# A change to a kernel

A Trainium2 kernel in raw Bass. Each change is traced through the code before it is run; then its result is given, and at the end why.

## The inputs

From the reference program:

~~~python
D_MODEL = 1024
BATCH = 1
SEQ = 256
DEPTH = 1
HEAD_DIM = 64
N_MOBA_HEADS = 6
N_DIL_HEADS = 6
N_MEM_HEADS = 4
N_MEM = 256
MOBA_BLOCK = 256
MOBA_TOPK = 3
MOBA_QCHUNK = 128
DIL_PATTERNS = ((128, 1), (512, 4), (2048, 16))
DIL_BLOCK = 128
D_FF = 2816
CONV_WIDTH = 3
ROPE_THETA = 10000.0
EPS = 1e-6
N_BRANCHES = 3
MOBA_W = N_MOBA_HEADS * HEAD_DIM
DIL_W = N_DIL_HEADS * HEAD_DIM
MEM_W = N_MEM_HEADS * HEAD_DIM
IN_COLS = 3 * MOBA_W + 3 * DIL_W + MEM_W + N_BRANCHES * D_MODEL
DEPTH_2 = 2
D_MIX = D_MODEL
ATT_HEADS = 8
ATT_HD = 64
D_ATT = ATT_HEADS * ATT_HD
D_CONV = 256
CONV_GROUPS = 4
CONV_K = 31
D_RNN = 256
RNN_BLOCKS = 4
RNN_BD = D_RNN // RNN_BLOCKS
RNN_CONV_K = 4
RG_C = 8.0
Q_BLOCK = 128
Q0, Q1 = 0, D_ATT
K0, K1 = Q1, Q1 + D_ATT
V0, V1 = K1, K1 + D_ATT
F0, F1 = V1, V1 + ATT_HEADS
C0, C1 = F1, F1 + 2 * D_CONV
R0, R1 = C1, C1 + D_RNN
G0, G1 = R1, R1 + D_RNN
N_IN = G1
PEER_HEADS = 8
N_KEYS = 128
N_EXPERTS = N_KEYS * N_KEYS
D_KEY = 256
TOPK = 16
def setup_inputs(seed=0):
    out = dict(first_inputs(seed))
    for name, value in second_inputs(seed + 1).items():
        if name != "x":
            out[name + "_2"] = value
    return out
def setup_inputs(seed=0):
    import zlib
    import numpy as np
    out = dict(_drawn_inputs(seed))
    spreads = {}
    factors = {'mix_norm_g': 4.765,
     'mem_norm_g': 8.0,
     'moba_q_norm_g': 8.0,
     'moba_k_norm_g': 8.0,
     'dil_q_norm_g': 8.0,
     'dil_k_norm_g': 8.0,
     'mem_q_norm_g': 8.0,
     'mem_k_norm_g': 8.0,
     'ffn_norm_g': 2.737,
     'ffn_conv_b': 4.315,
     'norm1_g_2': 5.037,
     'conv_dw_b_2': 32.623,
     'conv_ln_g_2': 53.928,
     'conv_ln_b_2': 58.96,
     'rg_conv_b_2': 3.269,
     'rg_b_r_2': 39.494,
     'rg_b_i_2': 34.232,
     'norm2_g_2': 39.928,
     'final_g_2': 35.173}
    for name, (base, spread) in spreads.items():
        noise = np.random.default_rng([zlib.crc32(name.encode()), seed]).standard_normal(out[name].shape)
        drawn = base * np.exp(spread * noise) if base else spread * noise
        out[name] = __import__('jax').numpy.asarray(drawn.astype(out[name].dtype))
    for name, factor in factors.items():
        out[name] = (out[name] * factor).astype(out[name].dtype)
    return out
~~~

## The kernel

This version passes the check below. Parts that the changes do not touch are left out, as marked.

~~~python
from contextlib import ExitStack
import numpy as np
import concourse.bass as bass
from concourse import mybir
ALU = mybir.AluOpType
ACT = mybir.ActivationFunctionType
AX = mybir.AxisListType.X
F32 = mybir.dt.float32
I32 = mybir.dt.int32
U32 = mybir.dt.uint32
P = 128
EPS = 1e-6
# ... lines 13 to 20 left out
NRING, NLATE = 6, 3
# ... lines 22 to 29 left out
HEADS = ((0, 12), (12, 24), (24, None))
B_HEAD, B_N2, B_FIN, B_END = 0, 384, 384 + 2048, 384 + 3072
S_QKV, S_GATE, S_MEM, S_BRANCH, S_OUT, S_UP, S_DOWN, S_MIX, S_END = 0, 10, 22, 24, 30, 34, 56, 67, 111
ORDER = [(0, 0), (0, 1), (1, 0), (1, 1)]
class Name:
    def __init__(self, key):
        self.key = key
# ... lines 37 to 46 left out
    def up(self, name, *key):
        if self.by_name:
            return self.name(name, *key)
        n = self.counts[name] = self.counts.get(name, 0) + 1
        assert self.values.setdefault((name, key), n) == n, (name, key)
        return self.sem(name), 1
    def at(self, name, *key):
        if self.by_name:
            return self.name(name, *key)
        return self.sem(name), self.values.get((name, key), 1)
# ... lines 57 to 59 left out
    def up(self):
        self.n += 1
        return self.sem, 1
    def now(self):
        return self.sem, self.n
# ... lines 65 to 67 left out
    def wait_ge(self, sem, value):
        if isinstance(sem, Name):
            self.eng.wait_ge(sem, value)
        elif self.seen.get(id(sem), 0) < value:
            self.eng.wait_ge(sem, value)
            self.seen[id(sem)] = value
# ... lines 74 to 90 left out
    def wait_ge(self, sem, value):
        if isinstance(sem, Name):
            self.way.append(("wait", sem.key))
        return self
    def then_inc(self, sem, value):
        if isinstance(sem, Name):
            self.way.append(("signal", sem.key))
        return self
    def matmul(self, out, lhsT, rhs, **k):
        return self.run(max(0.24, 0.03 + 0.00176 * wide(rhs)) * (0.75 if lhsT.shape[0] <= 64 else 1.0))
    def transpose(self, out, src, ident):
        return self.run(0.16)
    def activation(self, out, src, func, **k):
        own = func not in (ACT.Copy, ACT.Identity, ACT.Square)
        return self.run(0.22 + 0.00073 * wide(src) + 0.19 * ("accum_out" in k), (ACT.Exp if func == ACT.Tanh else func) if own else None)
# ... lines 106 to 117 left out
        self.bank, self.S, self.T, self.O = order, S, T, O
        self.scr, self.hT, self.tmp = scr, hT, tmp
# ... lines 120 to 145 left out
def program(nc, T, out):
    ctx = ExitStack()
    with ctx:
# ... lines 149 to 151 left out
        up, at = sig.up, sig.at
# ... lines 153 to 169 left out
        scr = sb("scr", 2816)
        keep = sb("keep", 2630)
        mixs = sb("mixs", 1024)
        tmp = sb("tmp", 3072)
        junk = sb("junk", 1024)
# ... lines 175 to 181 left out
        def bank(i):
            return psum[:, 512 * i:512 * i + 512]
# ... lines 184 to 194 left out
        kk4 = kk[:, :].rearrange("p (a h n) -> p a h n", a=2, h=8)
# ... lines 196 to 206 left out
        row_y = [osb[:, 1024 * t:1024 * t + 1024] for t in range(2)]
        top = sm[:, 0:256].rearrange("p (a h k) -> p a h k", a=2, h=8)
        topi = smi[:, 0:256].rearrange("p (a h k) -> p a h k", a=2, h=8)
        topf = junk[:, 0:256].rearrange("p (a h k) -> p a h k", a=2, h=8)
        best = sm[:, 256:384].rearrange("p (h k) -> p h k", h=8)
        besti = smi[:, 256:384].rearrange("p (h k) -> p h k", h=8)
        hilo = smi[:, 384:512]
        hf = junk[:, 256:512].rearrange("p (a h k) -> p a h k", a=2, h=8)
# ... lines 215 to 222 left out
        def pair(i):
# ... lines 224 to 229 left out
            at_ = (less[0] + i - 7) % NRING
# ... lines 231 to 235 left out
        def four(b):
            return bank(b).rearrange("p (b t) -> p b t", b=4)
# ... lines 238 to 248 left out
        room = {
            "B0": Room(range(8), (0, 6), (2,), (4,), scr, hT, tmp),
            "M00": Room((0, 1, 2, 3, 0, 1, 2, 3), (0,), (2,), (3,), arena[:, 0:2816], arena[:, 3072:5120], arena[:, 5120:8192]),
            "B1": Room((4, 5, 6, 7, 4, 5, 6, 7), (4,), (6,), (7,), scr, hT, tmp),
        }
        for m in ("M01", "M10", "M11"):
            room[m] = Room((4, 5, 1, 3, 4, 5, 6, 7), (4, 6), (1,), (3,), scr, hT, tmp)
        BEFORE = {"B0": (None, None), "M00": (0, None), "B1": (0, None), "M01": (1, "M00"), "M10": (1, "M01"), "M11": (1, "M10")}
        def places(s, t):
            raw = room[s].scr[:, 0:1792]
            return [(0, 768, raw[:, 0:768]), (768, 384, v1[:, t, 0:384]), (1152, 768, raw[:, 768:1536]),
                    (1920, 384, v1[:, t, 384:768]), (2304, 256, raw[:, 1536:1792])]
        def pieces(s, t, c):
            for first, width, to in places(s, t):
                a0, a1 = max(first, 512 * c), min(first + width, 512 * c + 512)
                if a0 < a1:
                    yield to[:, a0 - first:a1 - first], slice(a0 - 512 * c, a1 - 512 * c)
        def segments(s, t):
            raw = room[s].scr
# ... lines 268 to 278 left out
        def qT1(s):
            return room[s].scr[:, 1792:2816].rearrange("p (b t) -> p b t", b=8)
        def hT_tile(s):
            return room[s].hT[:, 0:1024].rearrange("p (k t) -> p k t", k=8)
        def hT_edge(s):
            return room[s].hT[:, 0:1040].rearrange("p (k t) -> p k t", k=8)
# ... lines 285 to 295 left out
        def mixer_units(s, t):
            scr_, nk = room[s].scr, 128 * (t + 1)
            qT = scr_[:, 1024:1536].rearrange("p (b t) -> p b t", b=4)
            Lh = scr_[0:104, 1536:2048].rearrange("p (h t) -> p h t", h=4)
# ... lines 300 to 306 left out
            nk = u.nk
            s3 = psum[:, 512 * n:512 * n + 1024].rearrange("p (h k) -> p h k", h=2)[:, :, 0:nk]
            return (s3, sm_.rearrange("p (h k) -> p h k", h=2)[:, :, 0:nk], e_.rearrange("p (h k) -> p h k", h=2)[:, :, 0:nk])
# ... lines 310 to 315 stand in the diff
            return n in vector_pairs
        def diags_of(n):
            return diags(on_tensor.get(n, 0) % 4)
        plan, gathers, takes, consumed = {e: [] for e in ENGINES}, [], [], {}
        ways, paced = {}, {}
        def measure(stage, meter):
            found = {}
            for s in STAGES:
                found[s], r = [], None
                while r != "end":
# ... lines 326 to 328 left out
                    for key in list(consumed.values())[known:]:
                        last = [way for way in found[s] if ("signal", key) in way][-1]
                        last.append(("used", key))
            consumed.clear()
            return found
        def make_plan():
# ... lines 335 to 344 left out
                    us = [sum(w[1] for w in way if w[0] == "run") for way in ways[e][s]]
                    left_of[e, s] = [sum(us[i:]) for i in range(len(us) + 1)]
# ... lines 347 to 354 stand in the diff
                asleep.discard("DMA")
            def load_slabs():
# ... lines 357 to 378 left out
            def ready(keys):
                return max((seen[k] for k in keys), default=0.0) if all(k in seen for k in keys) else None
            def step_ready(e, s):
                keys = []
                for what, *arg in ways[e][s][at_step[e, s]]:
                    if what == "run":
                        break
                    if what == "wait":
                        keys.append(arg[0])
                    if what == "take":
                        load_slabs()
                        keys.append(("slab", taken[0]))
                return ready(keys)
            def late():
# ... lines 393 to 395 left out
                left = sum(left_of[e, s][at_step[e, s]] for s in (("B1", "M01"), ("M01", "Q01", "M10"), ("M10", "Q10", "M11"))[tile] for e in ENGINES)
                return (128 * tile + 128 - counts["dot"]) * T_PACE < left
            def wish(e, s, i):
                if s == "Q00":
                    tile = ORDER.index((int(s[1]), int(s[2])))
                    routed = sum(1 for hh in range(4) if ("routed", *ORDER[tile], hh) in seen)
                    return 0.9 if len(gathers) > 128 * tile + 32 * routed - T_AHEAD else 1.5
                if e == "PE" and s == "M00" and at_step["PE", "B1"] < T_HEAD:
                    return 1.3
                return 1 + 0.01 * i
            def choices(e, now):
                full = sum(1 for n in landed if landed[n] <= now)
                tight = full >= sum(1 for key in slots.values() if key in seen or key[0] == "taken") - T_KEEP
                first = 0 if tight and not late() else 2
# ... lines 410 to 416 left out
                if e == "DVE":
                    n = counts["dot"]
                    if n < len(gathers):
                        l, t = ORDER[n // 128]
                        yield ready([("landed", n), ("xn", l, t)]), first, ("dot", n)
                if e == "ACT":
                    n = counts["weigh"]
                    if n < len(gathers):
                        keys = [("dot", n), ("gated", *ORDER[n // 128], n % 128 // 32)]
                        yield ready(keys), first, ("weigh", n)
                if e in waiting and waiting[e]:
# ... lines 428 to 434 stand in the diff
                        keys = [("weight", n)] if kind == "down" else [("down_mm", n)]
                        yield ready(keys), first + 0.1 if kind == "down" else -1, (kind, n)
# ... lines 437 to 459 left out
                        way += [("wait", ("down_mm", m)) for m in tensor[-4:-3]]
# ... lines 461 to 555 left out
        def tensor_program(pe, measured=False):
            w = Waits(pe)
            bank_free = {i: None for i in range(8)}
            def wait_bank(b):
                if bank_free[b] is not None:
                    w.wait_ge(*bank_free[b])
# ... lines 562 to 590 left out
            def feature_tile(s, b, hT_, name, *key):
                for i in range(4):
                    if i % 2 == 0:
                        weights, n = take(s)
                        wk = blocks_of(weights, 8, 256)
                    if i == 0:
                        wait_bank(b)
                    for k in range(8):
                        ins = pe.matmul(bank(b)[:, 128 * i:128 * i + 128], wk[:, k, 128 * (i % 2):128 * (i % 2) + 128], hT_[:, k, :],
                                        start=(k == 0), stop=(k == 7))
                    if i == 1:
                        ins.then_inc(*up("half", name, *key))
                        consumed[n] = ("half", name, *key)
                    if i == 3:
                        ins.then_inc(*up(name, *key))
                        consumed[n] = (name, *key)
                    yield 1
# ... lines 608 to 670 left out
            def begin(s):
# ... lines 672 to 674 left out
                if m is not None:
                    w.wait_ge(*at("gated", int(m[1]), int(m[2]), 3))
                    w.wait_ge(*at("qp", m, 3))
            def block(t):
                s = "B%d" % t
                r = room[s]
                b_, scr_, hTt, hTe = r.bank, r.scr, hT_tile(s), hT_edge(s)
# ... lines 682 to 735 left out
                yield from turn_tile(s, scr_[:, 0:1024], b_[6:8], "turned_a", at("att_out", s, 2), "o")
                for br, (kb, k0) in enumerate(((3, 0), (3, 3), (2, 6))):
                    if t:
                        for h in range(2):
                            yield from token_tile(s, b_[h], hTt, "gates", t, 2 * br + h)
                            bank_free[b_[h]] = at("gates_out", t, 2 * br + h)
                    for h in range(2):
# ... lines 743 to 753 left out
                        bank_free[b] = at("branch_out", t, br, h)
                        yield
                yield from turn_tile(s, scr_[:, 0:1024], b_[6:8], "turned_a", at("merged", t, 1), "m")
                w.wait_ge(*at("turned_a", s, "m", 1))
                for c in range(2):
                    yield from token_tile(s, b_[c], hTt, "wout", s, c)
                    bank_free[b_[c]] = at("wout_x", s, c)
# ... lines 761 to 763 left out
                yield from turn_tile(s, scr_[:, 1024:2048], b_[6:8], "turned_v", at("scaled", s, "f"), "f")
                w.wait_ge(*at("turned_v", s, "f", 1))
                for f in range(22):
# ... lines 767 to 778 left out
                    bank_free[b] = at("ffn_conv", t, f, 1)
# ... lines 780 to 794 left out
                for h in range(2):
                    bank_free[b_[6 + h]] = at("ffn_x", t, h)
            def first_gates():
                b_, hTt = room["B0"].bank, hT_tile("B0")
                w.wait_ge(*at("turned_v", "B0", "h", 1))
                for c in range(6):
                    after = at("gates_out", 0, c - 2) if c > 1 else at("mem_out", 1, 1) if c else at("turned_v", "B0", "h", 1)
                    yield from token_tile("G0", (b_[5], b_[3])[c % 2], hTt, "gates", 0, c, after=after)
# ... lines 803 to 812 stand in the diff
                yield
                yield from turn_tile(s, scr_[:, 0:1024], b_[6:8], "turned_v", at("scaled", s, "h"), "h")
                w.wait_ge(*at("turned_v", s, "h", 1))
                b = b_[0]
                yield from feature_tile(s, b, hTt, "conv_in", s)
                bank_free[b] = at("ypad", s)
                b = b_[1]
                yield from feature_tile(s, b, hTt, "rnn_in", s)
                bank_free[b] = at("xpad", s)
# ... lines 822 to 824 left out
                for k in range(8):
                    ins = pe.matmul(bank(b)[0:104, 0:128], wf3[:, k, :], hTt[:, k, :], start=(k == 0), stop=(k == 7))
                ins.then_inc(*up("forget", s))
                bank_free[b] = at("forget_out", s)
                yield
                yield from feature_tile(s, b_[0], hTt, "q", s)
                bank_free[b_[0]] = at("q_out", s)
                yield from feature_tile(s, b_[1], hTt, "k", s)
                bank_free[b_[1]] = at("k_out", s)
# ... lines 834 to 842 left out
                bank_free[b] = at("ln_var", s)
                yield
                yield from token_tile(s, b_[2], hTt, "v", s)
                bank_free[b_[2]] = at("v_out", s)
# ... lines 847 to 852 left out
                for i in range(4):
                    ins = pe.transpose(bank(b)[:, 128 * i:128 * i + 128], scr_[:, 128 * i:128 * i + 128], ident)
                ins.then_inc(*up("o_turn", s))
                bank_free[b] = at("o_out", s)
# ... lines 857 to 860 left out
                for c in range(2):
                    b = b_[6 + c]
                    yield from token_tile(s, b, mixT, "wout", s, c)
                    bank_free[b] = at("wout_x", s, c)
                    yield
                yield
                yield
# ... lines 868 to 889 stand in the diff
                w.wait_ge(*at("rnn_ri", s, 3))
                w.wait_ge(*at("yc", s, 1))
# ... lines 892 to 901 left out
            def down(n):
# ... lines 903 to 912 left out
                if k == 127:
                    for h in range(2):
                        bank_free[ADD[h]] = at("peer_x", n // 128, h)
# ... lines 916 to 930 left out
        def scalar_program(act, measured=False):
# ... lines 932 to 946 left out
            def turn_tile(s, key, banks, dst):
                for h in range(2):
                    if dst is not None:
                        w.wait_ge(*at("turn", s, key, h))
                        act.activation(dst[:, 4 * h:4 * h + 4, :], four(banks[h]), ACT.Copy).then_inc(*up("turned_a", s, key, h))
                    yield
                yield
            def attention(s, t, units, *free):
                r = room[s]
                for i in range(len(units) + 2):
# ... lines 957 to 973 left out
                    if 1 <= i <= len(units):
# ... lines 975 to 979 left out
                        act.activation(r.tmps[4 + j % 2][:, 0:256 * nb], bank(r.T[j % len(r.T)])[:, 0:256 * nb],
                                       ACT.Copy).then_inc(*up("att_p", s, j))
# ... lines 982 to 984 left out
            def begin(s):
                t, m = BEFORE[s]
                if t is not None:
# ... lines 988 to 994 stand in the diff
                    w.wait_ge(*at("angle", a))
                    act.activation(ang[:, a], ang[:, a], ACT.Sin).then_inc(*up("sine", a))
            def block(t):
                s = "B%d" % t
                r = room[s]
                b_, scr_, hTt = r.bank, r.scr, hT_tile(s)
                begin(s)
                yield from rms_tile(s, scr_[:, 0:1024], "h", (sig.sem("l_x%d" % t), 16))
# ... lines 1003 to 1007 left out
                def head_roots(g):
                    first, last = HEADS[g][0], HEADS[g][1] or (36 if t == 0 else 28)
                    root(s, "heads%d" % g, sm[:, 920 + first:920 + last])
                for c in range(5):
# ... lines 1012 to 1022 left out
                    for i, (d, of) in enumerate(pieces(s, t, c)):
                        act.activation(d, bank(b_[c % 2])[:, of], ACT.Copy, scale=sm[:, 641 + 3 * t:642 + 3 * t]).then_inc(*up("qkv_out", t, c, i))
# ... lines 1025 to 1028 left out
                if t == 0:
                    for u in range(2):
                        yield from turn_tile(s, "m%d" % u, b_[6:8], None)
                    for u in range(2):
# ... lines 1033 to 1035 left out
                        act.activation(mem_k[:, u, :], b[:, 0:256], ACT.Copy, scale=sm[:, 10 + u:11 + u]).then_inc(*up("mem_out", u, 0))
                        act.activation(v1[:, u, 768:1024], b[:, 256:512], ACT.Copy, scale=sm[:, 10 + u:11 + u]).then_inc(*up("mem_out", u, 1))
                        yield
                def heads():
                    head_roots(2)
                    yield
                    for i, (blocks, dst) in enumerate(query_key_groups(s, t)):
                        n = len(blocks)
                        w.wait_ge(*at("qk_turn", t, i))
                        act.activation(dst, bank(b_[i % 2])[:, 0:128 * n].rearrange("p (b t) -> p b t", b=n),
                                       ACT.Copy).then_inc(*up("qk_out", t, i))
                        yield
                    if t == 0:
                        w.wait_ge(*at("qk_turn", t, 4))
                        act.activation(k1T[:, 6:8, :].rearrange("p b t -> p (b t)"), bank(b_[0]), ACT.Copy).then_inc(*up("qk_out", t, 4))
# ... lines 1051 to 1090 left out
            def first_gates():
                b_ = room["B0"].bank
# ... lines 1093 to 1098 left out
            def mixer(l, t):
# ... lines 1100 to 1102 left out
                r = room[s]
                b_, scr_, tmp_, hTt = r.bank, r.scr, r.tmp, hT_tile(s)
                qT = scr_[:, 1024:1536].rearrange("p (b t) -> p b t", b=4)
                fa, fe = scr_[0:104, 2176:2304], scr_[0:104, 2304:2432]
                mixT = r.hT[:, 1024:2048].rearrange("p (k t) -> p k t", k=8)
                qp = tmp_[:, 0:2048].rearrange("p (b t) -> p b t", b=16)
                begin(s)
                yield from rms_tile(s, scr_[:, 0:1024], "h", at("ffn_x", t, 1) if l == 0 else at("peer_x", t, 1))
# ... lines 1111 to 1125 left out
                act.activation(qT, four(b_[0]), ACT.Copy).then_inc(*up("q_out", s))
                yield
                w.wait_ge(*at("k", s))
                act.activation(kT[:, :, tok], four(b_[1]), ACT.Copy).then_inc(*up("k_out", s))
                yield
                w.wait_ge(*at("v", s))
                act.activation(v23[:, t, :], bank(b_[2]), ACT.Copy).then_inc(*up("v_out", s))
# ... lines 1133 to 1135 left out
                act.activation(mixT[:, 0:4, :], four(b_[0]), ACT.Copy).then_inc(*up("o_out", s))
# ... lines 1137 to 1142 left out
                yield from rms_tile(s, row_y[t], "x", *before)
                yield
                yield from turn_tile(s, "x", b_[6:8], hTt)
                for c in range(4):
                    for _ in range(4):
# ... lines 1148 to 1154 stand in the diff
                yield from route(l, t, 0)
            def route(l, t, hh):
                s = "M%d%d" % (l, t)
                gt = gate[t][:, 32 * hh:32 * hh + 32]
                w.wait_ge(*at("gate_diff", s, hh))
                act.activation(gt, gt, ACT.Exp).then_inc(*up("gate_exp", s, hh))
                yield
            def rest(l, t):
                for hh in range(1, 4):
                    yield from route(l, t, hh)
            def recurrence(l, t):
                s = "M%d%d" % (l, t)
                lv = V_L + L_END * l
                nl, ii, aa, tt = (row_y[t][:, 256 * i:256 * i + 256] for i in range(4))
# ... lines 1169 to 1173 left out
                for g in range(2):
                    for bl in range(2):
                        c = lv + (L_BR, L_BI)[g] + bl
                        cols_ = slice(256 * g + 128 * bl, 256 * g + 128 * bl + 128)
                        act.activation(row_y[t][:, cols_], bank(room[s].bank[3])[:, cols_], ACT.Sigmoid,
# ... lines 1179 to 1186 left out
            def convolution(l, t):
                s = "M%d%d" % (l, t)
                lv = V_L + L_END * l
                mixT = room[s].hT[:, 1024:2048].rearrange("p (k t) -> p k t", k=8)
                root(s, "ln", junk[:, 256:384])
# ... lines 1192 to 1197 left out
            def weigh(n):
# ... lines 1199 to 1204 left out
                act.activation(wn, wn, ACT.Copy, scale=gate[t][:, k:k + 1]).then_inc(*up("weight", n))
# ... lines 1206 to 1211 left out
                act.activation(diags_of(n), ident, ACT.Copy, scale=wn).then_inc(*up("diag", n))
            def finish(t):
                s = "F%d" % t
                yield from rms_tile(s, row_y[t], "y", at("peer_x", 2 + t, 1), at("dot", 256 + 128 * t + 127))
# ... lines 1216 to 1228 left out
        def vector_program(v, measured=False):
            w = Waits(v)
            own = Steps(sig.sem("v_step"))
# ... lines 1232 to 1253 left out
            def turn_tile(s, key, gain, banks, dst):
                for h in range(2):
                    if gain is not None:
                        g_ = gain[:, 4 * h:4 * h + 4].unsqueeze(2).to_broadcast([P, 4, 128])
                        w.wait_ge(*at("turn", s, key, h))
                        w.wait_ge(sig.sem("l_v"), 16)
                        v.tensor_tensor(dst[:, 4 * h:4 * h + 4, :], four(banks[h]), g_, ALU.mult).then_inc(*up("turned_v", s, key, h))
                    yield
                yield
            def attention(s, t, units, out):
                r = room[s]
                for i in range(len(units) + 2):
# ... lines 1266 to 1295 left out
                    if i >= 2 and units[i - 2].last:
# ... lines 1297 to 1308 left out
                        v.tensor_tensor(y3, o3, dd.unsqueeze(2).to_broadcast([P, n, 64]), ALU.mult).then_inc(*up("att_out", s, u.n))
                    if i >= 2:
                        yield
            def begin(s):
                t, m = BEFORE[s]
                if t is not None:
# ... lines 1315 to 1321 stand in the diff
                w.wait_ge(*own.now())
                v.reciprocal(z, z).then_inc(*own.up())
                w.wait_ge(*own.now())
# ... lines 1325 to 1334 left out
            def rotary():
                ang = junk[:, 0:128].rearrange("p (a t f) -> p a t f", a=2, t=2)
                kf = junk[:, 128:256].rearrange("p (a t f) -> p a t f", a=2, t=2)
# ... lines 1338 to 1370 left out
            def block(t):
                s = "B%d" % t
                r = room[s]
                b_, scr_, hTt, hTe = r.bank, r.scr, hT_tile(s), hT_edge(s)
                merged, xs2 = scr_[:, 0:1024], scr_[:, 1024:2048]
                act = scr_[:, 0:2816].rearrange("p (f t) -> p f t", f=22)
# ... lines 1377 to 1379 left out
                yield from turn_tile(s, "h", vecs[:, V_MIX:V_MIX + 8], b_[6:8], hTt)
                segs = segments(s, t)
                nh = 36 if t == 0 else 28
                sq = [r.tmp[:, 384 * i:384 * i + 384] for i in range(8)]
                squared = {}
                def sums(g, *after):
                    first, last = HEADS[g][0], HEADS[g][1] or nh
                    hs, hy, ht = (sm[:, 880 + 40 * i + first:880 + 40 * i + last] for i in range(3))
                    for i, (u, v3, n, place, gain) in enumerate(segs):
# ... lines 1389 to 1397 left out
                        v.tensor_reduce(hs[:, place - first:place - first + n], q3, AX, ALU.add).then_inc(*own.up())
# ... lines 1399 to 1404 left out
                def norms(g):
                    first, last = HEADS[g][0], HEADS[g][1] or nh
# ... lines 1407 to 1456 left out
                def heads():
# ... lines 1458 to 1462 left out
                    yield from attention(s, t, block_units(s, t), scr_)
# ... lines 1464 to 1506 left out
                for f in range(22):
                    b, u = bank(b_[f % 4]), r.tmp[:, 256 * (f % 4):256 * (f % 4) + 256]
# ... lines 1509 to 1524 left out
                w.wait_ge(*at("ffn_down", t, 10))
                for h in range(2):
# ... lines 1527 to 1533 stand in the diff
                def top16(found, name, *key):
                    rr_ = []
                    for _, _, src in found:
                        rr_.append(rests[turns[0] % 4][:, 0:src.shape[-1]])
                        turns[0] += 1
                    firsts = []
                    for val, _, src in found:
                        v.max(val[:, 0:8], src).then_inc(*own.up())
                        firsts.append(own.now())
                    for (val, idx, src), done in zip(found, firsts):
                        w.wait_ge(*done)
                        v.max_index(idx[:, 0:8], val[:, 0:8], src).then_inc(*own.up())
                    w.wait_ge(*own.now())
                    for i, ((val, _, src), rest) in enumerate(zip(found, rr_)):
                        v.match_replace(rest, val[:, 0:8], src, -3e38).then_inc(*up(name, *key, i))
                    firsts = []
                    for i, ((val, _, src), rest) in enumerate(zip(found, rr_)):
                        w.wait_ge(*at(name, *key, i))
                        v.max(val[:, 8:16], rest).then_inc(*own.up())
                        firsts.append(own.now())
                    for (val, idx, src), rest, done in zip(found, rr_, firsts):
                        w.wait_ge(*done)
# ... lines 1556 to 1589 stand in the diff
                    yield
                    w.wait_ge(*own.now())
                    v.tensor_tensor(oh, oh, topf[:, a, hs_].unsqueeze(2).to_broadcast([P, 2, 16, 16]), ALU.mult).then_inc(*own.up())
                    yield
                    w.wait_ge(*own.now())
# ... lines 1595 to 1601 stand in the diff
                v.tensor_tensor(eidx[:, cols_], e1, e2, ALU.add).then_inc(*up("routed", l, t, hh))
                gt = gate[t][:, 32 * hh:32 * hh + 32]
                g3 = gt.rearrange("p (h k) -> p h k", h=2)
                gs = sm[:, 720 + 2 * hh:722 + 2 * hh]
                v.tensor_tensor(g3, best[:, hs_], best[:, hs_, 0:1].to_broadcast([P, 2, 16]), ALU.subtract).then_inc(*up("gate_diff", s, hh))
                yield
                w.wait_ge(*at("gate_exp", s, hh))
# ... lines 1609 to 1612 left out
                v.tensor_tensor(g3, g3, gs.unsqueeze(2).to_broadcast([P, 2, 16]), ALU.mult).then_inc(*up("gated", l, t, hh))
                yield
            def rest(l, t):
                w.wait_ge(*at("gated", l, t, 0))
                for hh in range(1, 4):
                    yield from route(l, t, hh)
            def mixer(l, t):
# ... lines 1620 to 1623 left out
                r = room[s]
                b_, scr_, tmp_, hTt = r.bank, r.scr, r.tmp, hT_tile(s)
                xs = scr_[:, 0:1024]
                Lh = scr_[0:104, 1536:2048].rearrange("p (h t) -> p h t", h=4)
                fz, fa, fe, f1, f2, f3 = (scr_[0:104, 2048 + 128 * i:2176 + 128 * i] for i in range(6))
# ... lines 1629 to 1634 left out
                yield from turn_tile(s, "h", vecs[:, V_N1 + 8 * l:V_N1 + 8 * l + 8], b_[6:8], hTt)
# ... lines 1636 to 1682 left out
                v.scalar_tensor_tensor(fz, fz, 0.0, f3, ALU.min, ALU.subtract).then_inc(*own.up())
# ... lines 1684 to 1696 left out
                yield from attention(s, t, mixer_units(s, t), scr_)
# ... lines 1698 to 1704 left out
                xn = row_y[t]
# ... lines 1706 to 1710 left out
                yield from turn_tile(s, "x", None, b_[6:8], None)
                for _ in range(16):
                    yield 1
# ... lines 1714 to 1720 stand in the diff
                i, c = slot_of.get(n, 0), 128 * t + k
                w.wait_ge(sig.sem("row%d" % i), landed_at.get(n, 16))
                w.wait_ge(*at("xn", l, t))
                row = pair(i)[:, 0:1024]
                v.tensor_tensor_reduce(out=row, in0=row, in1=row_y[t], scale=1.0, scalar=0.0, op0=ALU.mult, op1=ALU.add,
                                       accum_out=hid[:, c:c + 1]).then_inc(*up("dot", n))
            def down(n):
# ... lines 1728 to 1730 left out
                if last[0] // 128 == n // 128:
                    w.wait_ge(*at("accumulate", last[0]))
                v.scalar_tensor_tensor(x3[:, t, :], pair(slot_of.get(n, 0))[:, 1024:2048], wexp[:, c:c + 1], x3[:, t, :], ALU.mult,
                                       ALU.add).then_inc(*up("accumulate", n))
                last[0] = n
            def close(n):
                t = ORDER[n // 128][1]
                w.wait_ge(*at("down_mm", n))
                if last[0] // 128 == n // 128:
                    w.wait_ge(*at("accumulate", last[0]))
                for h in range(2):
                    add_to_x(t, h, ADD[h], "peer_x", n // 128, h)
            def recurrence(l, t):
                s = "M%d%d" % (l, t)
                l0, l1, l2, l3, l4 = (sm[:, 700 + 2 * i:702 + 2 * i] for i in range(5))
                nl, ii, aa, tt = (row_y[t][:, 256 * i:256 * i + 256] for i in range(4))
                dd = junk[:, 768:1024]
                mixT = room[s].hT[:, 1024:2048].rearrange("p (k t) -> p k t", k=8)
# ... lines 1749 to 1781 left out
            def convolution(l, t):
# ... lines 1783 to 1803 left out
                b = bank(room[s].bank[3])[:, 0:128]
                mean, var, rr, r2 = (junk[:, 128 * i:128 * i + 128] for i in range(4))
                sq3 = junk[:, 512:768]
# ... lines 1807 to 1809 left out
                v.tensor_tensor(b2(yc), b2(yc), mean.unsqueeze(1).to_broadcast([P, 2, 128]), ALU.subtract).then_inc(*own.up())
# ... lines 1811 to 1820 left out
                v.tensor_tensor(b2(yc), b2(yc), rr.unsqueeze(1).to_broadcast([P, 2, 128]), ALU.mult).then_inc(*up("ln_out", s))
                yield
            def finish(t):
                s, y = "F%d" % t, row_y[t]
# ... lines 1825 to 1829 left out
            last = [-1]
# ... lines 1831 to 1846 left out
        def gather_program(pool):
            w = Waits(pool)
            held = {}
            for n, i in gathers:
                (l, t), k = ORDER[n // 128], n % 128
# ... lines 1852 to 1859 stand in the diff
                    w.wait_ge(*at(*consumed.get(less[0] - NRING + i - 7, ("ffn_down", 1, 10))))
                w.wait_ge(*at("routed", l, t, k // 32))
# ... lines 1862 to 1866 left out
        def load_program(sp):
            w = Waits(sp)
            count = [0]
            def slab(i, width=SLOT):
                n = count[0]
                count[0] += 1
                if n >= NRING:
                    w.wait_ge(*at(*consumed.get(before(n), ("ffn_down", 1, 10))))
# ... lines 1875 to 1881 stand in the diff
                sp.dma_start(rgw[:, :], T["rgw"][l]).then_inc(sig.sem("l_rg"), 16)
                if l:
                    w.wait_ge(*at("forget", "M01"))
# ... lines 1885 to 1888 left out
            x_in = T["x"].rearrange("(t p) d -> p t d", p=P)
            def block(t):
# ... lines 1891 to 1894 left out
                for c in range(10):
                    slab(S_QKV + c)
                    if t == 0 and c == 3:
# ... lines 1898 to 1900 left out
                        sp.dma_start(mem3, T["mem"].rearrange("(t p) d -> p t d", p=P)).then_inc(sig.sem("l_m"), 16)
# ... lines 1902 to 1949 left out
            for t in range(2):
                w.wait_ge(*at("y", t))
                sp.dma_start(o3[:, t, :], row_y[t]).then_inc(sig.sem("l_out"), 16)
# ... lines 1953 to 1991 left out
    for at, m in ((K_MC, np.where(causal, 0.0, NEG)), (K_MD, np.where(counts > 0, 0.0, NEG)), (K_CD, counts)):
# ... lines 1993 to 1997 left out
        at = 64 * (h % 2) + h
        c[at + 32, K_SEL + h // 2] = 8.0
        c[at, K_SEL + 5 + h // 2] = 1.0
    for at in (0, 64):
# ... lines 2002 to 2004 left out
def kernel(**inputs):
# ... lines 2006 to 2016 left out
        for at in (0, 32, 64, 96):
# ... lines 2018 to 2032 left out
    keys = np.stack([a["peer_k1_2"], a["peer_k2_2"]], axis=1).transpose(0, 4, 1, 2, 3).reshape(2, P, 2048)
# ... lines 2034 to 2054 left out
    up = a["w_ffn_up"][0]
# ... lines 2056 to 2086 left out
~~~

## The check

Each version is built for the chip and then run in the instruction-level simulator with its race detector on. The run must end, and the outputs must be finite and agree with the reference within bounds. A version can fail by a data race, a semaphore race, a deadlock, NaN or inf, wrong values, a read of memory that it has not written, or a refusal by the build. The simulator fills memory that was never written with NaN and refuses most reads of bytes that still belong to an earlier tile. The race detector takes semaphore waits and drains, with what follows from them, as order. Queue order serves between TensorE's matmuls and transposes, except in the row-tile case below; on another engine it does not order a compute instruction's write after an earlier compute instruction's read, whatever the distance. It also counts as data races, when nothing orders them, two engines on one PSUM bank and 32-partition quadrant, reads included; two matmuls from different row tiles of one tiling mode into one bank and quadrant; and two Pool instructions in which different Q7 cores both read or both write the same 16 partitions, the cores being counted from each operand's start partition. A wait on an engine's compute instruction covers its earlier compute instructions. Most reads of SBUF or PSUM bytes last written under another tensor's name are refused, padding included.

## Change 1, to the kernel above

~~~diff
--- before.py
+++ after.py
@@ -310,6 +310,9 @@
         def tops_of(t, i):
             mx = sm[:, 864 + 8 * t:872 + 8 * t].rearrange("p (a h) -> p a h", a=4)
             return mx[:, i % 2, :], mx[:, 2 + i % 2, :]
+        def key_bank(s, hh):
+            return room[s].bank[(0, 2, 1, 3)[hh]]
+        ARENA_FREE = (("wq", "M00", 0), ("wq", "M00", 3), ("key_scores", "M00", 3), ("key_scores", "M00", 3))
         tables = T["peer"]
         vector_pairs, on_tensor = set(), {}
         def on_vector(n):
@@ -347,8 +350,8 @@
             def signal(key, when):
                 seen[key] = when + T_HOP
                 asleep.clear()
-                if key == ("key_scores", "M00", 1, 1):
-                    for i in range(4):
+                for i in range(4):
+                    if key == ARENA_FREE[i]:
                         seen["free", i] = when + T_HOP
             def request(queue, n, when, mb):
                 queues[queue].append([n, when, mb])
@@ -428,7 +431,7 @@
                     n = waiting[e][0]
                     if e == "PE":
                         keys = [("diag", n)] + [("peer_x", n // 128 - 1, h) for h in range(2) if n >= 128 and n % 128 == 0]
-                        keys += [("top_rest", "M00", 1, a, 1) for a in range(2) if n == 0]
+                        keys += [("top_rest", "M00", hh, 1, 1) for hh in range(2) if n == 0]
                         yield ready(keys), first + 0.1, ("down", n)
                     else:
                         kind, n = n
@@ -803,10 +806,9 @@
             def mixer(l, t):
                 s = "M%d%d" % (l, t)
                 r = room[s]
-                b_, scr_, tmp_ = r.bank, r.scr, r.tmp
+                b_, scr_ = r.bank, r.scr
                 hTt = hT_tile(s)
                 mixT = r.hT[:, 1024:2048].rearrange("p (k t) -> p k t", k=8)
-                qp = tmp_[:, 0:2048].rearrange("p (b t) -> p b t", b=16)
                 begin(s)
                 yield
                 yield
@@ -868,22 +870,26 @@
                 yield
                 yield from turn_tile(s, row_y[t], b_[6:8], "turned_a", at("xn", l, t), "x")
                 w.wait_ge(*at("turned_a", s, "x", 1))
-                for c in range(4):
-                    yield from feature_tile(s, b_[c], hTt, "wq", s, c)
-                    bank_free[b_[c]] = at("qp", s, c)
-                yield
+                for c in range(5):
+                    if c < 4:
+                        b = b_[(1, 3)[c % 2]]
+                        yield from feature_tile(s, b, hTt, "wq", s, c)
+                        bank_free[b] = at("qp", s, c)
+                    if c:
+                        yield from key_scores(s, c - 1)
+            def key_scores(s, hh):
+                l, b = int(s[1]), key_bank(s, hh)
+                qp = room[s].tmp[:, 0:2048].rearrange("p (b t) -> p b t", b=16)
                 w.wait_ge(sig.sem("l_kk"), 16 * (l + 1))
-                w.wait_ge(*at("qp", s, 3))
-                for hh in range(2):
-                    for a in range(2):
-                        b = b_[2 * a + hh]
-                        wait_bank(b)
-                        for h in range(4):
-                            ins = pe.matmul(bank(b)[:, 128 * h:128 * h + 128], qp[:, 2 * (4 * hh + h) + a, :], kk4[:, a, 4 * hh + h, :],
-                                            start=True, stop=True)
-                        ins.then_inc(*up("key_scores", s, hh, a))
-                        bank_free[b] = at("top_rest", s, 2 * hh + 1, a, 1)
-                        yield
+                w.wait_ge(*at("qp", s, hh))
+                wait_bank(b)
+                for a in range(2):
+                    for h in range(2):
+                        ins = pe.matmul(bank(b)[:, 256 * a + 128 * h:256 * a + 128 * h + 128], qp[:, 2 * (2 * hh + h) + a, :],
+                                        kk4[:, a, 2 * hh + h, :], start=True, stop=True)
+                ins.then_inc(*up("key_scores", s, hh))
+                bank_free[b] = at("top_rest", s, hh, 1, 1)
+                yield
             def convolution(l, t):
                 s = "M%d%d" % (l, t)
                 sums, sq3 = bank(room[s].bank[3])[:, 0:128], junk[:, 512:768]
@@ -988,7 +994,7 @@
                     w.wait_ge(*at("ffn_x", t, 1))
                 if m is not None:
                     w.wait_ge(*at("gated", int(m[1]), int(m[2]), 3))
-                    w.wait_ge(*at("key_scores", m, 1, 1))
+                    w.wait_ge(*at("key_scores", m, 3))
             def rotary():
                 ang = junk[:, 0:128].rearrange("p (a t f) -> p a t f", a=2, t=2)
                 for a in range(2):
@@ -1148,7 +1154,7 @@
                         yield
                     w.wait_ge(*at("wq", s, c))
                     w.wait_ge(*at("att_out", s, 0))
-                    act.activation(qp[:, 4 * c:4 * c + 4, :], four(b_[c]), ACT.Copy).then_inc(*up("qp", s, c))
+                    act.activation(qp[:, 4 * c:4 * c + 4, :], four(b_[(1, 3)[c % 2]]), ACT.Copy).then_inc(*up("qp", s, c))
                 yield
                 for _ in range(4):
                     yield
@@ -1315,7 +1321,7 @@
                     w.wait_ge(*at("ffn_down", t, 10))
                     w.wait_ge(*at("ffn_x", t, 1))
                 if m is not None:
-                    w.wait_ge(*at("key_scores", m, 1, 1))
+                    w.wait_ge(*at("key_scores", m, 3))
                     w.wait_ge(*at("qp", m, 3))
             def log1p(e_, z, z2, p_):
                 v.tensor_scalar(z, e_, 2.0, None, ALU.add).then_inc(*own.up())
@@ -1527,7 +1533,7 @@
                     add_to_x(t, h, b_[6 + h], "ffn_x", t, h)
             def route(l, t, hh):
                 s = "M%d%d" % (l, t)
-                b_ = room[s].bank
+                b = bank(key_bank(s, hh))
                 spare, cand = (mixs, row_y[1]) if s == "M00" else (room[s].tmp[:, 1024:2048], room[s].tmp[:, 2048:3072])
                 rests = [spare[:, 256 * i:256 * i + 256] for i in range(4)]
                 turns = [0]
@@ -1556,34 +1562,50 @@
                         v.max_index(idx[:, 8:16], val[:, 8:16], rest).then_inc(*own.up())
                 hs_ = slice(2 * hh, 2 * hh + 2)
                 cand_ = cand[:, 512 * (hh % 2):512 * (hh % 2) + 512]
-                c4 = cand_.rearrange("p (h i j) -> p h i j", h=2, i=16)
+                c3 = cand_.rearrange("p (h n) -> p h n", h=2)
                 oh = cand_.rearrange("p (h k j) -> p h k j", h=2, k=16)
+                w.wait_ge(*at("key_scores", s, hh))
                 for a in range(2):
-                    c = 256 * (hh % 2)
-                    b = bank(b_[2 * a + hh // 2])
-                    top16([(top[:, a, 2 * hh + i, :], topi[:, a, 2 * hh + i, :], b[:, c + 128 * i:c + 128 * i + 128])
+                    top16([(top[:, a, 2 * hh + i, :], topi[:, a, 2 * hh + i, :], b[:, 256 * a + 128 * i:256 * a + 128 * i + 128])
                            for i in range(2)], "top_rest", s, hh, a)
                     yield
                     yield
                 w.wait_ge(*own.now())
                 v.tensor_copy(topf[:, :, hs_, :], topi[:, :, hs_, :]).then_inc(*own.up())
-                v.tensor_tensor(c4, top[:, 0, hs_].unsqueeze(3).to_broadcast([P, 2, 16, 16]),
-                                top[:, 1, hs_].unsqueeze(2).to_broadcast([P, 2, 16, 16]), ALU.add).then_inc(*own.up())
-                yield
-                w.wait_ge(*own.now())
-                top16([(best[:, 2 * hh + i, :], besti[:, 2 * hh + i, :], cand_[:, 256 * i:256 * i + 256]) for i in range(2)],
+                for first, last, n, at_ in ((0, 3, 16, 0), (3, 16, 4, 48)):
+                    m = last - first
+                    v.tensor_tensor(c3[:, :, at_:at_ + m * n].rearrange("p h (i j) -> p h i j", i=m),
+                                    top[:, 0, hs_, first:last].unsqueeze(3).to_broadcast([P, 2, m, n]),
+                                    top[:, 1, hs_, 0:n].unsqueeze(2).to_broadcast([P, 2, m, n]), ALU.add).then_inc(*own.up())
+                yield
+                w.wait_ge(*own.now())
+                top16([(best[:, 2 * hh + i, :], besti[:, 2 * hh + i, :], cand_[:, 256 * i:256 * i + 100]) for i in range(2)],
                       "best_rest", s, hh)
                 yield
                 yield
                 bi, hl = smi[:, 256 + 32 * hh:288 + 32 * hh], hilo[:, 32 * hh:32 * hh + 32]
+                hi, lo = (hf[:, a, hs_].rearrange("p h k -> p (h k)") for a in range(2))
+                w.wait_ge(*own.now())
+                v.tensor_scalar(hl, bi, 4, None, ALU.logical_shift_right).then_inc(*own.up())
+                w.wait_ge(*own.now())
+                v.tensor_copy(lo, hl).then_inc(*own.up())
+                w.wait_ge(*own.now())
+                v.tensor_scalar(hl, bi, 2, None, ALU.logical_shift_right).then_inc(*own.up())
+                w.wait_ge(*own.now())
+                v.tensor_copy(hi, hl).then_inc(*own.up())
+                w.wait_ge(*own.now())
+                v.scalar_tensor_tensor(hi, hi, -9.0, lo, ALU.add, ALU.max).then_inc(*own.up())
+                yield
+                e1, e2 = (junk[:, 512 + 128 * a + 32 * hh:544 + 128 * a + 32 * hh] for a in range(2))
+                w.wait_ge(*own.now())
+                v.tensor_scalar(e1, hi, 4.0, 36.0, ALU.mult, ALU.add).then_inc(*own.up())
+                w.wait_ge(*own.now())
+                v.scalar_tensor_tensor(e1, hi, 16.0, e1, ALU.mult, ALU.min).then_inc(*own.up())
+                w.wait_ge(*own.now())
+                v.tensor_copy(lo, bi).then_inc(*own.up())
+                w.wait_ge(*own.now())
+                v.tensor_tensor(lo, lo, e1, ALU.subtract).then_inc(*own.up())
                 for a in range(2):
-                    w.wait_ge(*own.now())
-                    if a == 0:
-                        v.tensor_scalar(hl, bi, 4, None, ALU.logical_shift_right).then_inc(*own.up())
-                    else:
-                        v.tensor_scalar(hl, bi, 15, None, ALU.bitwise_and).then_inc(*own.up())
-                    w.wait_ge(*own.now())
-                    v.tensor_copy(hf[:, a, hs_].rearrange("p h k -> p (h k)"), hl).then_inc(*own.up())
                     w.wait_ge(*own.now())
                     v.tensor_tensor(oh, hf[:, a, hs_].unsqueeze(3).to_broadcast([P, 2, 16, 16]),
                                     iota.unsqueeze(1).unsqueeze(1).to_broadcast([P, 2, 16, 16]), ALU.is_equal).then_inc(*own.up())
@@ -1595,7 +1617,6 @@
                     v.tensor_reduce(ef[:, a, hs_], oh, AX, ALU.add).then_inc(*up("expert", s, hh, a))
                     yield
                     w.wait_ge(*at("expert", s, hh, a))
-                e1, e2 = (junk[:, 512 + 128 * a + 32 * hh:544 + 128 * a + 32 * hh] for a in range(2))
                 cols_ = slice(128 * t + 32 * hh, 128 * t + 32 * hh + 32)
                 v.tensor_scalar(e1, e1, 128.0, float(16384 * l), ALU.mult, ALU.add).then_inc(*own.up())
                 w.wait_ge(*own.now())
@@ -1714,7 +1735,6 @@
                 yield
                 for _ in range(4):
                     yield
-                w.wait_ge(*at("key_scores", s, 1, 1))
                 yield from route(l, t, 0)
             def dot(n):
                 (l, t), k = ORDER[n // 128], n % 128
@@ -1852,8 +1872,7 @@
                 if i in held:
                     w.wait_ge(*at("accumulate" if on_vector(held[i]) else "down_mm", held[i]))
                 elif i < 4:
-                    w.wait_ge(*at("key_scores", "M00", 1, 1))
-                    w.wait_ge(*at("qp", "M00", 3))
+                    w.wait_ge(*at(*ARENA_FREE[i]))
                 elif i < 7:
                     w.wait_ge(*at("att_over", 1))
                 else:
@@ -1875,7 +1894,7 @@
                 sp.dma_start(slot(n)[:, 0:width], T["slabs"][i][:, 0:width]).then_inc(sig.sem("slab%d" % place(n)), 16)
             def small(l):
                 if l:
-                    w.wait_ge(*at("key_scores", "M01", 1, 1))
+                    w.wait_ge(*at("key_scores", "M01", 3))
                 sp.dma_start(kk[:, :], T["keys"][l]).then_inc(sig.sem("l_kk"), 16)
                 if l:
                     w.wait_ge(*at("rnn_gates", "M01"))
~~~

### Trace

1. Hunks in order.
 - `key_bank` and `ARENA_FREE` are added: a score bank per `hh`, and a release event for each of the four arena slots.
 - The planner's `signal` and the `down` key list are renamed to match.
 - Tensor `mixer`: `wq` tiles alternate between `b_[1]` and `b_[3]`, interleaved with a new `key_scores(s, hh)` that puts both `a` halves in one bank.
 - Scalar `begin` waits on `key_scores m 3`; the `qp` copy reads `b_[(1, 3)[c % 2]]`.
 - Vector `begin` is renamed. `route` waits per `hh`, uses 100 candidates in place of 256, and decodes the index anew in `hf`, `hilo` and `junk`.
 - Vector `mixer` loses its wait on `key_scores s, 1, 1`.
 - The gather waits on `ARENA_FREE[i]`; `small` waits on `key_scores M01 3`.

2. Candidates. Are 100 enough? A pair (i, j) of two sorted lists can be in the top 16 only if (i+1)(j+1) <= 16. For i = 0..2 all 16 j are kept, 48 columns at 0. For i = 3..15, j <= 3 is required, and 13*4 = 52 columns stand at 48. The total is 100, matching `cand_[:, 256 * i:256 * i + 100]`. Both adds write disjoint columns of `c3`, and the following `w.wait_ge(*own.now())` covers both. This closes.

3. Decode. `hi` = max((bi>>2) - 9, bi>>4).
 - bi = 0: max(-9, 0) = 0.
 - bi = 47: max(2, 2) = 2.
 - bi = 48: max(3, 3) = 3.
 - bi = 52: max(4, 3) = 4.
 - bi = 99: max(15, 6) = 15.
 The base is min(16hi, 4hi+36): 32 for hi 2, 48 for hi 3, 96 for hi 15. So bi = 99 gives lo = 3 and bi = 47 gives lo = 15. Values are correct and exact in fp32. Each step is preceded by a wait on `own`, including the second write of `hl` after `v.tensor_copy(lo, hl)`.

4. Does `e1` as scratch spoil `ef`? `e1` is written and consumed by `v.tensor_tensor(lo, lo, e1, ALU.subtract)` with waits between. The a = 0 reduction into `ef` comes after further waits, and `e1, e1, 128.0` is read last. The line defining `ef` is left out, but the final use of `e1` as expert numbers fits the same bytes. No fault is visible.

5. PSUM banks, M00: order (0,1,2,3,...), so score banks are 0, 2, 1, 3 and `wq` banks are 1, 3, 1, 3. Trips:
 - c = 0: wq0 in bank 1.
 - c = 1: wq1 in bank 3, scores 0 in bank 0.
 - c = 2: wq2 in bank 1 after qp 0, scores 1 in bank 2.
 - c = 3: wq3 in bank 3 after qp 1, scores 2 in bank 1 after qp 2.
 - c = 4: scores 3 in bank 3 after qp 3.
 `wait_bank` uses the latest `bank_free` each time. Release is `top_rest, s, hh, 1, 1`, the last `match_replace` that reads the bank; later reads go to `rest`. For M01 the score banks are 4, 1, 5, 3 and `wq` banks 5, 3, with the same argument. Columns 256a+128h fill 512 exactly.

6. Does `key_scores` read the right `qp`? For hh it reads indices 2*(2hh+h)+a, that is 4hh..4hh+3, and copy c = hh writes `qp[:, 4 * c:4 * c + 4, :]`. The wait `at("qp", s, hh)` suffices for the read.

7. Arena slots, 2048 columns each if the pairs lie in order (the `pair` body is left out). Slot 0 covers `scr`; slot 1 covers the end of `scr` and hT 0:1024, last read by wq 3; slots 2 and 3 cover mixT and tmp, where `qp` is last read by scores 3. `ARENA_FREE` names wq 0, wq 3, scores 3, scores 3. That agrees. `kk` reload after scores 3 of M01 covers all four, since matmuls complete in program order.

8. The removed wait. Formerly `w.wait_ge(*at("key_scores", s, 1, 1))` preceded `route(l, t, 0)`, so all of `qp` was dead when any route began. Now route 0 waits only on `key_scores s, 0`. Which bytes does route write? `spare, cand = (mixs, row_y[1]) if s == "M00" else (room[s].tmp[:, 1024:2048], room[s].tmp[:, 2048:3072])`.
 For M00 this is `mixs` and `row_y[1]`, away from `qp`.
 For M01, M10 and M11 the rests are tmp 1024:2048. `qp` is `tmp_[:, 0:2048]`, 16 blocks of 128, so blocks 8..15 are exactly tmp 1024:2048. Those are qp 2 and qp 3.

9. Trips for M01, hh = 0. With a = 0, `turns` is 0, 1, so `match_replace` writes tmp 1024:1152 and 1280:1408, `qp` blocks 8 and 10. With a = 1 it writes 1536:1664 and 1792:1920, blocks 12 and 14. The best stage writes rests 0 and 1 again, tmp 1024:1124 and 1280:1380.
 Meanwhile ScalarE writes blocks 8..11 by the copy c = 2, waiting only on `wq s, 2` and `att_out s, 0`; c = 3 writes 12..15. TensorE reads them in scores 2 and 3, waiting on `qp` and the bank.

10. Is there an order after all? The vector side waits on scores 0 and its own steps, none of which follow qp 2. TensorE issues wq2 after scores 0, and its waits are `qp` 0 for the bank and the slab; none depends on a `match_replace` of route 0. Scores 1 waits for its own bank's older reader. Could interleaved work order it? A `weigh` on ScalarE waits for a `dot` on VectorE, and that could place the first rests before qp 2 by chance. Then the best stage of route 0 would still have to follow scores 2, which reads block 8; no printed wait says so, and two more `wq` tiles of 32 matmuls lie between scores 0 and scores 3. Covering every pair in all three rooms by chance is improbable. The Trainium skill's architecture page says engines run in parallel and synchronize only through semaphores, so nothing else closes this.

11. Consequence beside the race: a rest written after the qp 2 copy corrupts the queries of scores 2, or the copy destroys a rest before `v.max(val[:, 8:16], rest)`. Either could also give wrong values, but the unordered access is reported first.

12. Weighing. Candidate arithmetic, banks and arena releases close. The deciding place is `spare` for M01, M10 and M11: VectorE's `match_replace` into tmp 1024:2048 against ScalarE's `qp` copies 2 and 3 and TensorE's reads, once the full wait is gone. The forecast is a data race in SBUF, with wrong values as the second possibility.

Verdict before the run: it fails with a data race (chance of passing: 6 in 100).

### Result

The version failed with a data race.

~~~text
RaceCondition: Single-core race (core 0)
WRITE(tmp) without proper synchronization with prior op READ(tmp) which is DVE instruction #1373, but this WRITE is only synchronized with DVE instructions through #1363.
Prior Instruction I-6856 : DVE MaxIndex wait:S[v_step]>=693 out=[dt.uint32@smi_set+8:[[512, 128], [1, 8]]] in=[dt.float32@sm_set+8:[[1024, 128], [1, 8]], dt.float32@tmp_set+1024:[[3072, 128], [1, 128]]]  update:S[v_step]++1
Current Instruction I-1747 : ACT Activation wait:S[wq]>=7 out=[dt.float32@tmp_set+1024:[[3072, 128], [1, 512]]] in=[dt.float32@psum_set+2560:[[4096, 128], [1, 512]], 0, 1, 0] func=ActivationFunctionType.Copy  update:S[qp]++1
~~~

## Trying a fix

Steps 8 to 10 found it. DVE #1373, `MaxIndex` I-6856, reads M01's first rest at tmp 1024:1152; ACT I-1747, the `qp` copy for c = 2, writes tmp 1024:1536 waiting on wq>=7. Rests need bytes outside `qp`; restoring the full wait would undo the overlap.

~~~diff
--- before.py
+++ after.py
@@ -1535,6 +1535,6 @@
                 s = "M%d%d" % (l, t)
                 b = bank(key_bank(s, hh))
-                spare, cand = (mixs, row_y[1]) if s == "M00" else (room[s].tmp[:, 1024:2048], room[s].tmp[:, 2048:3072])
-                rests = [spare[:, 256 * i:256 * i + 256] for i in range(4)]
+                spare, cand = (mixs, row_y[1]) if s == "M00" else (room[s].tmp[:, 2048:2560], room[s].tmp[:, 2560:3072])
+                rests = [spare[:, 128 * i:128 * i + 128] for i in range(4)]
                 turns = [0]
                 def top16(found, name, *key):
@@ -1562,5 +1562,5 @@
                         v.max_index(idx[:, 8:16], val[:, 8:16], rest).then_inc(*own.up())
                 hs_ = slice(2 * hh, 2 * hh + 2)
-                cand_ = cand[:, 512 * (hh % 2):512 * (hh % 2) + 512]
+                cand_ = cand[:, 0:512]
                 c3 = cand_.rearrange("p (h n) -> p h n", h=2)
                 oh = cand_.rearrange("p (h k j) -> p h k j", h=2, k=16)
~~~

Rests are now at most 128 wide, so four take 512 columns and `cand_` the other 512 of tmp 2048:3072, clear of `qp`. One candidate buffer serves successive routes, because the wait on `expert` covers the last read of `oh` before the next route writes. The risk is an earlier left-out user of those tmp columns, or another access that leaned on the removed wait and was hidden. Passing is likelier than not. Chance of passing: 77 in 100.

The patched version passed the check.

The run confirms the cure: in M01, M10 and M11 rests and candidates now lie in tmp 2048:3072, off `qp`, and the check passes; the patched version was not run on a chip. The wait per `hh` and its overlap stay. Given up are the candidate halves that alternated with `hh % 2`, in M00 too; successive routes reuse one half, ordered by the waits inside `route`. That no left-out line conflicts over those columns was a guess, which the pass bears out for the check.

## Why change 1 failed

The rule is the check's: a write must be ordered after an earlier read by another engine. Before the change, `w.wait_ge(*at("key_scores", s, 1, 1))` ahead of route 0 protected these lines, since the scores it names come after every `qp` copy. A chip is exposed too: the Trainium skill's architecture page says engines synchronize only through semaphores and calls unsynced access to the same memory a real hazard.

The trace in hindsight. The forecast was right. Steps 8 to 10 decided it, and their finding holds; step 10 passes over one order, the best stage before the `qp` copy c = 2, which would also do and which no printed wait gives. The reported pair is a read of rest 0 against copy c = 2, which the steps imply though step 9 lists the writes.

Step 4 left the line defining `ef` unread, and step 7 assumed the slot layout because the body of `pair` is left out. The patched version keeps the decode, the 100 candidates, the bank alternation and `ARENA_FREE`, so its pass settles those doubts for the check. Wrong values, named in step 11 as a second consequence, were not reported; the run shows only the race.

To carry over. When one wait for a whole stage is split into waits per part, list every scratch buffer laid over that stage's operands, and check that each write and read of it is still ordered against the writes and reads of the operands on the bytes that they share.
